# A change to a kernel

A Trainium2 kernel in Tile. Each change is traced through the code before it is run; then its result is given, and at the end why.

## The inputs

From the reference program:

~~~python
D_MODEL = 1024
BATCH = 1
SEQ = 256
DEPTH = 2
N_MIXERS = 3
SSD_EXPAND = 2
SSD_D_INNER = SSD_EXPAND * D_MODEL
SSD_HEADDIM = 64
SSD_N_HEADS = SSD_D_INNER // SSD_HEADDIM
SSD_N_GROUPS = 4
SSD_HEADS_PER_GROUP = SSD_N_HEADS // SSD_N_GROUPS
SSD_D_STATE = 128
SSD_CONV_WIDTH = 4
SSD_CHUNK = 128
SSD_CONV_DIM = SSD_D_INNER + 2 * SSD_N_GROUPS * SSD_D_STATE
SSD_IN_DIM = SSD_D_INNER + SSD_CONV_DIM + SSD_N_HEADS
MOBA_HEAD_DIM = 64
MOBA_N_HEADS = D_MODEL // MOBA_HEAD_DIM
MOBA_BLOCK = 256
MOBA_TOPK = 3
MOBA_Q_BLOCK = 128
CONV_KERNEL = 31
PEER_N_KEYS = 128
PEER_N_EXPERTS = PEER_N_KEYS * PEER_N_KEYS
PEER_HEADS = 8
PEER_TOPK = 16
PEER_QUERY_DIM = 256
PEER_HALF = PEER_QUERY_DIM // 2
PEER_TOKEN_BLOCK = 128
PLE_DIM = 256
LN_EPS = 1e-5
DEEPNORM_ALPHA = (2 * DEPTH) ** 0.25
DEEPNORM_BETA = (8 * DEPTH) ** -0.25
kernel_name = 'hybrid_ssd_moba_conformer_peer_deepnorm'
~~~

The reference program's inputs, by name, type and shape:

~~~text
x: float32 [1, 256, 1024]
p: float32 [2, 1, 256, 256]
ssd_w_in: float32 [1, 1024, 5152]
ssd_conv_w: float32 [1, 4, 3072]
ssd_conv_b: float32 [1, 3072]
ssd_dt_bias: float32 [1, 32]
ssd_a_log: float32 [1, 32]
ssd_d: float32 [1, 32]
ssd_norm_g: float32 [1, 2048]
ssd_w_out: float32 [1, 2048, 1024]
moba_w_qkv: float32 [1, 1024, 3072]
moba_w_out: float32 [1, 1024, 1024]
conv_w_pw1: float32 [0, 1024, 2048]
conv_b_pw1: float32 [0, 2048]
conv_w_dw: float32 [0, 31, 1024]
conv_b_dw: float32 [0, 1024]
conv_ln_g: float32 [0, 1024]
conv_ln_b: float32 [0, 1024]
conv_w_pw2: float32 [0, 1024, 1024]
peer_w_q: float32 [2, 1024, 2048]
peer_sub_keys: float32 [2, 8, 2, 128, 128]
peer_u: float32 [2, 16384, 1024]
peer_v: float32 [2, 16384, 1024]
ln_mix_g: float32 [2, 1024]
ln_mix_b: float32 [2, 1024]
ln_ffn_g: float32 [2, 1024]
ln_ffn_b: float32 [2, 1024]
ple_w_gate: float32 [2, 1024, 1024]
ple_w_proj: float32 [2, 256, 1024]
~~~

## The kernel

This version passes the check below. Parts that the changes do not touch are left out, as marked.

~~~python
from contextlib import ExitStack
import concourse.bass as bass
import concourse.tile as tile
from concourse import mybir
from concourse._compat import with_exitstack
F32 = mybir.dt.float32
F32R = mybir.dt.float32r
F16 = mybir.dt.float16
U32 = mybir.dt.uint32
AF = mybir.ActivationFunctionType
OP = mybir.AluOpType
AX = mybir.AxisListType.X
PSUM = bass.MemoryType.PSUM
DRAM = bass.MemoryType.DRAM
P = 128
T = 256
D = 1024
KD = D // P
LN_EPS = 1e-5
ALPHA = (2 * 2) ** 0.25
NEG = -1e30
PLAIN = range(6)
TAIL = 5
TURNS = (126, 127, 1, 2)
ORDER = (0, 4, 1, 5, 2, 6, 3, 7)
SPLIT = ((0, 0), (0, 1), (1, 0))
C_IDENT, C_IOTA, C_TRI, C_ALIBI, C_END = 0, 128, 256, 384, 896
P_CONVW, P_CONVB, P_D, P_NG, P_LN, P_ALOG, P_DTB, P_END = 0, 96, 120, 136, 152, 216, 248, 280
class Pace:
    def __init__(self, tc):
        self.tc = tc
        self.marks = ()
    def weave(self, main, side):
        done = 0
        for i, m in enumerate(main):
            m()
            want = len(side) * (i + 1) // len(main)
            with self.after(self.marks):
                while done < want:
                    if side[done]:
                        side[done]()
                    done += 1
    def after(self, marks):
        stack = ExitStack()
        for ins in marks:
            stack.enter_context(self.tc.issue_after(ins))
        return stack
class Net:
    def __init__(self, ctx, tc, dram):
        self.tc, self.nc, self.dram = tc, tc.nc, dram
        nc = self.nc
        pool = lambda name, **kw: ctx.enter_context(tc.tile_pool(name=name, bufs=1, **kw))
        self.const = pool("const")
        self.state = pool("state")
        self.stream = pool("stream")
        self.ps = pool("ps", space=PSUM)
        self.scratch = pool("scratch", space=DRAM)
        self.uid = 0
        self.pace = Pace(tc)
        self.weave = self.pace.weave
        self.after = self.pace.after
        self.xT = self.state.tile([P, 2, KD, T], F32R, name="xT")
        self.norm_marks = {}
        self.x_m = self.scratch.tile([P, 2, D], F32, name="x_m")
        self.x_d = [self.scratch.tile([P, 2, D], F32, name=f"x_d{i}") for i in range(2)]
        self.pp_d = [self.scratch.tile([P, 2, D], F32, name=f"pp_d{i}") for i in range(2)]
    def constants(self, pool):
        nc = self.nc
        self.ident = self.const.tile([P, P], F32, name="ident")
        nc.sync.dma_start(self.ident, self.dram["consts"][:, C_IDENT:C_IOTA])
        self.params = pool.tile([P, P_END], F32, name="params")
        nc.sync.dma_start(self.params, self.dram["params"])
        self.mhalf = self.const.tile([P, 2], F32, name="mhalf")
        nc.vector.memset(self.mhalf, -0.5)
    def iotas(self, pool):
        c = pool.tile([P, P], F32, tag="bn", bufs=1, name="iota_c")
        self.nc.sync.dma_start(c, self.dram["consts"][:, C_IOTA:C_TRI])
        self.iota = self.const.tile([P, P], F16, name="iota")
        self.nc.scalar.copy(self.iota, c)
    def name(self, s):
        self.uid += 1
        return f"{s}_{self.uid}"
    def mm(self):
        return self.ps.tile([P, 512], F32, tag="mm", bufs=2, name=self.name("mm"))
    def acc(self):
        return self.ps.tile([P, 512], F32, tag="acc", bufs=4, name=self.name("acc"))
    def accs(self):
        return [[self.acc() for _ in range(2)] for _ in range(2)]
    def aux(self):
        return self.ps.tile([P, 512], F32, tag="aux", bufs=2, name=self.name("aux"))
    def raw(self):
        return self.stream.tile([P, 1024], F32, tag="raw", bufs=4, name=self.name("raw"))
    def split(self, hi, lo, src):
        a = self.nc.scalar.copy(hi, src)
        b = self.nc.vector.tensor_tensor(lo, src, hi.bitcast(F32), op=OP.subtract)
        return a.ins, b.ins
    def chunk(self, src, w=1024, parts=1, hl=None, after=()):
        raw = self.raw()
        if hl is None:
            hl = self.stream.tile([P, 2, 1024], F32R, tag="hl", bufs=4, name=self.name("hl"))
        n = w // parts
        for k in range(parts):
            r = slice(k * n, (k + 1) * n)
            dma = self.nc.sync.dma_start(raw[:, r], src[:, r])
            with self.after(after):
                hi, lo = self.split(hl[:, 0, r], hl[:, 1, r], raw[:, r])
            self.pace.marks = (dma.ins, hi, lo)
        return hl
    def plain(self, src):
        raw = self.raw()
        dma = self.nc.sync.dma_start(raw, src)
        self.pace.marks = (dma.ins,)
        return raw
    def mm3(self, out, lhs, rhs, start, stop):
        for i, (a, b) in enumerate(SPLIT):
            self.last_mm = self.nc.tensor.matmul(out, lhs(a), rhs(b), start=start and i == 0, stop=stop and i == 2).ins
    def stationary(self, out, hl, m=P, ks=range(KD)):
        for k in ks:
            self.mm3(out, lambda a: hl[:, a, k * m:(k + 1) * m], lambda b: self.xT[:, b, k, :],
                     k == 0, k == KD - 1)
    def halves(self, out, hl, ks=range(KD)):
        o = out.rearrange("p (b t) -> p b t", b=2)
        for k in ks:
            c = slice(k * P, (k + 1) * P)
            self.nc.tensor.matmul(o, hl[:, 0, c], self.xT[:, :, k, :], start=k == 0, stop=False)
            self.nc.tensor.matmul(out[:, :T], hl[:, 1, c], self.xT[:, 0, k, :], start=False, stop=k == KD - 1)
    def moving(self, out, hl, xk, first, last, c=slice(0, 512)):
        for k in range(2):
            self.mm3(out, lambda a: xk(a, k), lambda b: hl[:, b, k * 512 + c.start:k * 512 + c.stop],
                     first and k == 0, last and k == 1)
    def xk(self, kp, tb):
        return lambda a, k: self.xT[:, a, 2 * kp + k, tb * P:(tb + 1) * P]
    def load_xT(self, j):
        raw = self.xT32[:, 2 * j:2 * j + 2, :].rearrange("p k t -> p (k t)")
        self.nc.sync.dma_start(raw, self.dram["xT"][j])
        f = lambda a: self.xT[:, a, 2 * j:2 * j + 2, :].rearrange("p k t -> p (k t)")
        self.split(f(0), f(1), raw)
    def load_gb(self, gb, which):
        src = self.dram["ln"][which].rearrange("(o j) d -> o j d", o=1).to_broadcast([P, 2, D])
        self.nc.sync.dma_start(gb, src)
    def turn(self, x, tb, h):
        pt = self.mm().rearrange("p (k t) -> p k t", k=4)
        for k in range(4):
            self.nc.tensor.transpose(pt[:, k], x[:, tb, (4 * h + k) * P:(4 * h + k + 1) * P], self.ident)
        d = lambda a: self.xT[:, a, 4 * h:4 * h + 4, tb * P:(tb + 1) * P]
        return self.split(d(0), d(1), pt)[1]
    def ln_sums(self, tb, acc, x, dump, pool, scales=None):
        nc = self.nc
        sm = pool.tile([P, 6], F32, tag="ln_s", bufs=2, name=self.name("ln_s"))
        for h in range(2):
            v = x[:, tb, h * 512:(h + 1) * 512]
            a, scale, b = (v, ALPHA, acc[h]) if scales is None else (acc[h], scales[:, tb:tb + 1], v)
            nc.vector.scalar_tensor_tensor(v, a, scale, b, op0=OP.mult, op1=OP.add, accum_out=sm[:, h:h + 1])
        mean, neg, var = sm[:, 2:3], sm[:, 3:4], sm[:, 4:5]
        nc.vector.tensor_scalar(neg, sm[:, 0:1], sm[:, 1:2], -1.0 / D, op0=OP.add, op1=OP.mult)
        nc.vector.tensor_scalar(mean, sm[:, 0:1], sm[:, 1:2], 1.0 / D, op0=OP.add, op1=OP.mult)
        square = nc.scalar.activation(dump, x[:, tb, :], AF.Square, bias=neg, accum_out=var).ins
        return mean, var, square
    def ln_scale(self, tb, sums, x, gb, junks, keep=None, turns=True):
        nc = self.nc
        mean, var, square = sums
        junk = junks[:, tb]
        for h in range(2):
            c = slice(h * 512, (h + 1) * 512)
            nc.vector.scalar_tensor_tensor(junk[:, c], x[:, tb, c], mean, gb[:, 0, c], op0=OP.subtract, op1=OP.mult)
        nc.vector.tensor_scalar(var, var, 1.0 / D, LN_EPS, op0=OP.mult, op1=OP.add)
        nc.gpsimd.tensor_tensor(var, var, self.mhalf[:, :1], op=OP.pow)
        for h in range(2):
            c = slice(h * 512, (h + 1) * 512)
            last = nc.vector.scalar_tensor_tensor(x[:, tb, c], junk[:, c], var, gb[:, 1, c], op0=OP.mult, op1=OP.add).ins
            if turns:
                last = self.turn(x, tb, h)
# ... lines 173 to 175 left out
    def layer_norm(self, tb, acc, x, gb, junks, dump, pool):
        self.ln_scale(tb, self.ln_sums(tb, acc, x, dump, pool), x, gb, junks, turns=False)
    def ple_load(self, i, pool):
        self.pT = pool.tile([P, 2, 2, T], F32R, tag="ce", bufs=4, name="pT")
        raw = self.raw()[:, :512]
        self.nc.sync.dma_start(raw, self.dram["pT"][i])
        f = lambda a: self.pT[:, a].rearrange("p k t -> p (k t)")
        self.split(f(0), f(1), raw)
        tile = lambda: pool.tile([P, 2, 1024], F32R, tag="ac", bufs=4, name=self.name("ppw"))
        self.ppw = [self.chunk(self.dram["w_pp"][i, h], hl=tile()) for h in range(2)]
    def end_mixer(self, i, accs, x, gb, dump, pool, last, lhs, scales=None):
        for tb in range(2):
            for n, (h, kp, hl, tbs) in enumerate(last):
                if tb not in tbs:
                    continue
                final = not any(h == q[0] for q in last[n + 1:])
                first = scales is not None and not any(h == q[0] for q in last[:n])
                self.moving(accs[tb][h], hl, lhs(kp, tb), first, final)
        junks = pool.tile([P, 2, D], F32, tag="nhl", bufs=2, name="junks")
        sums = [self.ln_sums(tb, accs[tb], x, dump, pool, scales) for tb in range(2)]
        self.ln_scale(0, sums[0], x, gb, junks, self.x_d[i])
        self.pr = pool.tile([P, 2, D], F32, tag="ac", bufs=4, name="pr")
        def project(tb, h):
            pp = self.aux() if h == 0 else self.acc()
            self.moving(pp, self.ppw[h], lambda a, k: self.pT[:, a, k, tb * P:(tb + 1) * P], True, True)
            c = slice(h * 512, (h + 1) * 512)
            self.nc.scalar.copy(self.pr[:, tb, c], pp)
            self.nc.sync.dma_start(self.pp_d[i][:, tb, c], self.pr[:, tb, c])
        for tb, h in ((0, 0), (1, 0), (0, 1)):
            project(tb, h)
        self.ln_scale(1, sums[1], x, gb, junks, self.x_d[i], turns=False)
        self.turn(x, 1, 0)
        project(1, 1)
        last = self.turn(x, 1, 1)
        self.norm_marks[1] = self.norm_marks[1][:1] + (last,)
    def ssd(self):
        nc, dram = self.nc, self.dram
        with self.tc.tile_pool(name="ssd", bufs=1) as pool:
            self.pool = pool
            self.xT32 = pool.tile([P, KD, T], F32, name="xT32")
            w_dt = pool.tile([P, 256], F32, name="w_dt")
            nc.sync.dma_start(w_dt, dram["w_dt"])
            self.load_xT(0)
            for j in range(1, 4):
                self.load_xT(j)
            self.first = self.chunk(dram["w_xbc"][16])
            self.constants(pool)
            self.ones = pool.tile([P, P], F32, name="ones")
            nc.vector.memset(self.ones, 1.0)
            self.tri = pool.tile([P, P], F32, name="tri")
            nc.sync.dma_start(self.tri, dram["consts"][:, C_TRI:C_ALIBI])
            x = pool.tile([P, 2, D], F32, name="xn")
            self.grp, self.zs, self.ns, self.ys, self.ac, self.ce, self.sq, self.rs = ({} for _ in range(8))
            self.last = []
            ins = [self.ssd_in(g) for g in range(4)]
            zs = [self.ssd_z(g) for g in range(4)]
            ssm = [self.ssd_mix(g) for g in range(4)]
            norm = [self.ssd_norm(g) for g in range(4)]
            out = [self.ssd_out(g, x) for g in range(4)]
            seg = [[lambda g=g, c=c, k=k: self.ssd_seg(g, c, slice(4 * k, 4 * k + 4)) for c in range(2) for k in range(2)]
                   for g in range(4)]
            decay = self.ssd_decay(pool, w_dt)
            self.weave(ins[0], decay)
            rows = [lambda g=g: self.ssd_rows(g) for g in range(4)]
            self.weave(ins[1], [lambda: self.iotas(pool)] + rows[:2] + seg[0] + rows[2:] + seg[1])
            exp = [lambda g=g: self.ssd_exp(g) for g in range(4)]
            self.weave(zs[0] + zs[1], seg[2] + exp[:1] + seg[3] + ssm[0][:7] + exp[1:] + ssm[0][7:])
            self.ssd_silu(0)
            self.ssd_silu(1)
            def load():
                nc.sync.dma_start(x, dram["x"].rearrange("(b p) d -> p b d", p=P))
                for tb in range(2):
                    nc.scalar.activation(x[:, tb], x[:, tb], AF.Copy, scale=ALPHA)
            def roots():
                pq = self.aux()
                with self.after((self.last_mm,)):
                    self.ssd_sums(3, pq)
                self.ssd_root(3, pq)
            self.weave(ins[2] + out[0], norm[0] + ssm[1][:4] + [load] + ssm[1][4:])
            self.weave(ins[3] + zs[2], norm[1] + ssm[2])
            self.ssd_silu(2)
            gb = pool.tile([P, 2, D], F32, tag="ac", bufs=4, name="gb")
            self.weave(zs[3], [lambda: self.load_gb(gb, 0), lambda: self.ple_load(0, pool)])
            self.ssd_silu(3)
            self.weave(out[1], norm[2] + ssm[3])
            self.weave(out[2], norm[3] + [roots])
            self.weave(out[3], [])
            dump = pool.tile([P, D], F32, tag="y", bufs=2, name="dump")
            self.end_mixer(0, self.oacc, x, gb, dump, pool, self.last,
                           lambda kp, tb: lambda a, k: self.ns[3][:, a, 2 * kp + k, tb * P:(tb + 1) * P], self.rs[3])
    def ssd_decay(self, pool, w):
        nc, prm = self.nc, self.params
        t = lambda shape, name: pool.tile(shape, F32, name=name)
        pd = self.mm()
        for k in range(KD):
            nc.tensor.matmul(pd[:32, :T], w[:, 32 * k:32 * k + 32], self.xT32[:, k, :], start=k == 0, stop=k == KD - 1)
        tmp = pool.tile([P, 4, 2, 32], F32, name="dt_tmp")
        x, e, s, s2 = (tmp[:, k] for k in range(4))
        ax, q = s2, e
        V, S = nc.vector, nc.scalar
        ea = t([P, 32], "ea")
        self.dt = t([P, 2, 32], "dt_n")
        self.acum = t([P, 2, 32], "acum")
        self.dtd = t([P, 32], "dtd")
        dta = t([P, 2, 32], "dta")
        rows = t([32, T], "acum_r")
        def start():
            V.tensor_copy(rows, pd[:32, :T])
            pt = self.aux()[:, :64].rearrange("p (c h) -> p c h", c=2)
            for c in range(2):
                nc.tensor.transpose(pt[:, c, :], rows[:, c * P:(c + 1) * P], self.ident[:32, :32])
            V.tensor_tensor(x, pt, prm[:, None, P_DTB:P_END].to_broadcast([P, 2, 32]), op=OP.add)
            V.scalar_tensor_tensor(ax, x, -1.0, x, op0=OP.mult, op1=OP.max)
            S.activation(e, ax, AF.Exp, scale=-1.0)
            S.activation(ea, prm[:, P_ALOG:P_DTB], AF.Exp)
        def series():
            V.tensor_scalar(s, e, 2.0, None, op0=OP.add)
            V.reciprocal(s, s)
            V.tensor_tensor(s, s, e, op=OP.mult)
            V.tensor_tensor(s2, s, s, op=OP.mult)
            V.tensor_scalar(q, s2, 1.0 / 19, None, op0=OP.mult)
        def horner(k):
            V.scalar_tensor_tensor(q, q, 1.0 / (2 * k + 1), s2, op0=OP.add, op1=OP.mult)
        def softplus():
            V.scalar_tensor_tensor(q, q, 1.0, s, op0=OP.add, op1=OP.mult)
            V.tensor_scalar(x, x, 0.0, None, op0=OP.max)
            V.scalar_tensor_tensor(self.dt, q, 2.0, x, op0=OP.mult, op1=OP.add)
            V.scalar_tensor_tensor(dta, self.dt, -1.0, ea[:, None, :].to_broadcast([P, 2, 32]), op0=OP.mult, op1=OP.mult)
        def sums():
            pr = self.aux()
            for c in range(2):
                nc.tensor.matmul(pr[:32, c * P:(c + 1) * P], dta[:, c, :], self.tri, start=True, stop=True)
            V.tensor_copy(rows, pr[:32, :T])
            self.rows = self.scratch.tile([32, T], F32, name="rows_d")
            nc.sync.dma_start(self.rows, rows)
            pa = self.aux()
            nc.tensor.matmul(pa[:, :64], self.tri, dta.rearrange("p c h -> p (c h)"), start=True, stop=True)
            nc.tensor.matmul(pa[:, 64:96], self.ones, dta[:, 0, :], start=True, stop=True)
            V.tensor_copy(self.acum, pa[:, :64].rearrange("p (c h) -> p c h", c=2))
            V.tensor_tensor(self.dtd, pa[:, 64:96], self.acum[:, 0, :], op=OP.subtract)
        return [start, None, series] + [lambda k=k: horner(k) for k in range(8, 0, -1)] + [softplus, sums]
    def tl(self, shape, tag, bufs, dt=F32):
        return self.pool.tile(shape, dt, tag=tag, bufs=bufs, name=self.name(tag))
    def conv(self, dst, hl, c):
        nc, prm = self.nc, self.params
        pc = self.mm()
        self.stationary(pc[:, :T], hl)
        raw = self.tl([P, T], "cv_raw", 2)
        y = self.tl([P, T], "cv_y", 2)
        w = lambda k: prm[:, P_CONVW + 4 * c + k:P_CONVW + 4 * c + k + 1]
        nc.scalar.copy(raw, pc[:, :T])
        nc.scalar.activation(y, pc[:, :T], AF.Identity, bias=prm[:, P_CONVB + c:P_CONVB + c + 1], scale=w(3))
        for k in range(3):
            d = 3 - k
            nc.vector.scalar_tensor_tensor(y[:, d:], raw[:, :T - d], w(k), y[:, d:], op0=OP.mult, op1=OP.add)
        self.last_silu = nc.scalar.activation(dst, y, AF.Silu).ins
    def ssd_in(self, g):
        def step(j):
            if j == 0:
                self.grp[g] = (self.tl([P, T], "bf", 2), self.tl([P, T], "cf", 2), self.tl([P, 4, T], "xs", 2))
            b, c, xs = self.grp[g]
            n, dst = ((16 + g, b), (20 + g, c))[j] if j < 2 else (4 * g + j - 2, xs[:, j - 2, :])
            self.conv(dst, self.first if g + j == 0 else self.chunk(self.dram["w_xbc"][n]), n)
        return [lambda j=j: step(j) for j in range(6)]
    def ssd_z(self, g):
        def step(j):
            if j == 0:
                self.zs[g] = self.tl([P, 4, T], "z", 2)
            pz = self.mm()
            if 4 * g + j in PLAIN:
                raw = self.plain(self.dram["w_z"][4 * g + j])
                for k in range(KD):
                    self.nc.tensor.matmul(pz[:, :T], raw[:, k * P:(k + 1) * P], self.xT32[:, k, :],
                                          start=k == 0, stop=k == KD - 1)
            else:
                self.stationary(pz[:, :T], self.chunk(self.dram["w_z"][4 * g + j]))
            self.nc.scalar.copy(self.zs[g][:, j, :], pz[:, :T])
        return [lambda j=j: step(j) for j in range(4)]
    def ssd_silu(self, g):
        with self.after((self.last_exp,)):
            self.nc.scalar.activation(self.zs[g], self.zs[g], AF.Silu)
    def ssd_rows(self, g):
        ac = self.ac[g] = self.tl([P, 8, 2, P], "ac", 4)
        self.nc.sync.dma_start(ac, self.rows[8 * g:8 * g + 8].rearrange("(o h) (c l) -> o h c l", o=1, c=2)
                               .to_broadcast([P, 8, 2, P]))
        self.ce[g] = self.tl([P, 8, P], "ce", 4)
    def ssd_seg(self, g, c, hs):
        nc, ac = self.nc, self.ac[g]
        if c == 1:
            nc.scalar.copy(self.ce[g][:, hs, :], ac[:, hs, 1, :])
        for h in range(hs.start, hs.stop):
            v, b = ac[:, h, c, :], self.acum[:, c, 8 * g + h:8 * g + h + 1]
            nc.vector.tensor_scalar(v, v, b, 0.0, op0=OP.subtract, op1=OP.min)
    def ssd_exp(self, g):
        nc, ac = self.nc, self.ac[g]
        with self.after((self.last_silu,)):
            if g == 0:
                nc.scalar.activation(self.dtd, self.dtd, AF.Exp)
            nc.scalar.activation(self.ce[g], self.ce[g], AF.Exp)
            self.last_exp = nc.scalar.activation(ac, ac, AF.Exp).ins
        if g == 0:
            nc.vector.tensor_tensor(self.dtd, self.dtd, self.dt[:, 0, :], op=OP.mult)
    def ssd_mix(self, g):
        nc, prm = self.nc, self.params
        hs = slice(8 * g, 8 * g + 8)
        v = {}
        def turn(px, c):
            for j in range(4):
                nc.tensor.transpose(px[:, j * P:(j + 1) * P], v["xs"][:, j, c * P:(c + 1) * P], self.ident)
        def scaled(px, tag, bufs, factor):
            x = self.tl([P, 8, 64], tag, bufs)
            nc.vector.tensor_tensor(x, px.rearrange("p (h q) -> p h q", h=8), factor.to_broadcast([P, 8, 64]), op=OP.mult)
            return x
        def enter():
            v["bf"], v["cf"], v["xs"] = self.grp[g]
            p, px = self.aux(), self.aux()
            with self.after((self.last_mm,)):
                for c in range(2):
                    sl = slice(c * P, (c + 1) * P)
                    nc.tensor.matmul(p[:, sl], v["bf"][:, sl], v["cf"][:, sl], start=True, stop=True)
                nc.tensor.transpose(p[:, T:T + P], v["bf"][:, :P], self.ident)
                if g:
                    self.ssd_sums(g - 1, p[:, 384:388])
                turn(px, 0)
            if g:
                self.ssd_root(g - 1, p[:, 384:388])
            v["bn"] = self.tl([P, P], "bn", 1)
            nc.scalar.copy(v["bn"], p[:, T:T + P])
            v["xe"] = scaled(px, "xe", 1, self.dtd[:, hs, None])
            v["x", 0] = scaled(px, "xd", 4, self.dt[:, 0, hs, None])
            v["cb"] = self.tl([P, 2, P], "cbm", 2)
            nc.vector.tensor_tensor(v["cb"], p[:, :T].rearrange("p (c l) -> p c l", c=2),
                                    self.tri[:, None, :].to_broadcast([P, 2, P]), op=OP.mult)
        def weights(c):
            e = self.ac[g][:, :, c, :]
            nc.vector.tensor_tensor(e, e, v["cb"][:, c:c + 1, :].to_broadcast([P, 8, P]), op=OP.mult)
        def carry():
            px, pst = self.aux(), self.aux()
            with self.after((self.last_mm,)):
                nc.tensor.matmul(pst, v["bn"], v["xe"].rearrange("p h q -> p (h q)"), start=True, stop=True)
                turn(px, 1)
            v["x", 1] = scaled(px, "xd", 4, self.dt[:, 1, hs, None])
            v["st"] = self.tl([P, 512], "st", 2)
            nc.scalar.copy(v["st"], pst)
        def decayed():
            ce = self.ce[g]
            nc.vector.tensor_tensor(ce, ce, v["cf"][:, None, P:].to_broadcast([P, 8, P]), op=OP.mult)
        def heads():
            y = self.ys[g] = self.tl([P, 4, T], "y", 2)
            py = [self.aux().rearrange("p (j c l) -> p j c l", j=2, c=2) for _ in range(2)]
            lanes = lambda j: [(2 * j + k, py[j // 2][64 * k:64 * k + 64, j % 2]) for k in range(2)]
            with self.after((self.last_mm,)):
                for j in range(4):
                    for c in range(2):
                        for h, o in lanes(j):
                            nc.tensor.matmul(o[:, c], v["x", c][:, h, :], self.ac[g][:, h, c, :], start=True, stop=c == 0)
                    for h, o in lanes(j):
                        nc.tensor.matmul(o[:, 1], v["st"][:, 64 * h:64 * h + 64], self.ce[g][:, h, :], start=False, stop=True)
            for j in range(4):
                nc.vector.scalar_tensor_tensor(y[:, j, :], v["xs"][:, j, :], prm[:, P_D + 4 * g + j:P_D + 4 * g + j + 1],
                                               py[j // 2][:, j % 2].rearrange("p c l -> p (c l)"), op0=OP.mult, op1=OP.add)
        return [enter, lambda: weights(0), None, carry, lambda: weights(1), decayed, None, heads]
    def ssd_norm(self, g):
        nc, prm = self.nc, self.params
        def gate(j):
            y = self.ys[g][:, j, :]
            nc.vector.tensor_tensor(y, y, self.zs[g][:, j, :], op=OP.mult)
            if j == 0:
                self.ns[g] = self.tl([P, 2, 4, T], "nhl", 2, F32R)
                self.sq[g] = self.tl([P, T], "sq", 2)
                nc.scalar.activation(self.sq[g], y, AF.Square)
            else:
                t = self.tl([P, T], "sqt", 2)
                nc.scalar.activation(t, y, AF.Square)
                nc.gpsimd.tensor_tensor(self.sq[g], self.sq[g], t, op=OP.add)
            n, gain = self.ns[g], prm[:, P_NG + 4 * g + j:P_NG + 4 * g + j + 1]
            hi = n[:, 0, j, :]
            nc.scalar.activation(hi, y, AF.Identity, scale=gain)
            nc.vector.scalar_tensor_tensor(n[:, 1, j, :], y, gain, hi.bitcast(F32), op0=OP.mult, op1=OP.subtract)
        return [lambda j=j: gate(j) for j in range(4)]
    def ssd_sums(self, g, pq):
        for tb in range(2):
            self.nc.tensor.matmul(pq[:, 2 * tb:2 * tb + 2], self.sq[g][:, tb * P:(tb + 1) * P], self.ones[:, :2],
                                  start=True, stop=True)
    def ssd_root(self, g, pq):
        nc = self.nc
        rs = self.rs[g] = self.tl([P, 2], "rs", 2)
        nc.vector.tensor_scalar(rs, pq[:, 0:4:2], 1.0 / 512, LN_EPS, op0=OP.mult, op1=OP.add)
        nc.gpsimd.tensor_tensor(rs, rs, self.mhalf, op=OP.pow)
    def ssd_out(self, g, x):
        def step(kp, h):
            hl = self.chunk(self.dram["w_so"][(2 * g + kp) * 2 + h])
            if kp + h == 0:
                self.oacc = self.accs()
            if g == 3:
                self.last.append((h, kp, hl, (0, 1)))
                return
            for tb in range(2):
                acc = self.oacc[tb][h]
                self.moving(acc, hl, lambda a, k: self.ns[g][:, a, 2 * kp + k, tb * P:(tb + 1) * P], kp == 0, kp == 1)
                if kp:
                    v = x[:, tb, h * 512:(h + 1) * 512]
                    self.nc.vector.scalar_tensor_tensor(v, acc, self.rs[g][:, tb:tb + 1], v, op0=OP.mult, op1=OP.add)
        return [lambda kp=kp, h=h: step(kp, h) for kp in range(2) for h in range(2)]
    def value_head(self):
        acc = [self.acc() for _ in range(2)]
        hls = [self.chunk(self.dram["w_v"][kp], after=self.norm_marks[1]) for kp in range(4)]
        for kp in range(4):
            self.moving(acc[0], hls[kp], self.xk(kp, 0), kp == 0, kp == 3)
        self.head = (acc, hls)
    def moba(self):
        nc, dram = self.nc, self.dram
        with self.tc.tile_pool(name="moba", bufs=1) as pool:
            self.pool = pool
            alibi = pool.tile([P, 2, T], F32, name="alibi")
            v = pool.tile([P, 2, D], F32, name="v")
            ks = {}
            def value(h):
# ... lines 494 to 503 left out
                for tb in range(2):
                    nc.scalar.copy(v[:, tb, h * 512:(h + 1) * 512], acc[tb])
            qs = {}
            halves = (range(KD // 2), range(KD // 2, KD))
            def project(into, n):
                p, hl = self.mm(), self.chunk(dram["w_qk"][n])
                def half(i):
                    self.halves(p, hl, halves[i])
                    if i:
                        t, low = self.tl([P, T], "qk"[n % 2], 2), self.tl([P, T], "low", 2)
                        into[n // 2] = t
                        nc.scalar.copy(low, p[:, T:])
                        nc.vector.tensor_tensor(t, p[:, :T], low, op=OP.add)
                return half
# ... lines 518 to 521 left out
            def softmax(j, psc):
                lg, mx, sm = self.tl([P, 2, 2, T], "lg", 2), self.tl([P, 2, 2], "mx", 2), self.tl([P, 2, 2], "sm", 2)
                for h2 in range(2):
                    slope = 2.0 ** (-8.0 * (2 * j + h2 + 1) / 16)
                    for tb in range(2):
                        w = (tb + 1) * P
                        src = psc[h2][:, (T, 0)[tb]:(T, 0)[tb] + w]
                        nc.vector.scalar_tensor_tensor(lg[:, h2, tb, :w], alibi[:, tb, :w], 8.0 * slope, src,
                                                       op0=OP.mult, op1=OP.add)
                for h2 in range(2):
# ... lines 532 to 540 left out
                for tb in range(2):
                    l = lg[:, :, tb, :(tb + 1) * P]
                    nc.vector.tensor_tensor(l, l, sm[:, :, tb, None].to_broadcast([P, 2, (tb + 1) * P]), op=OP.mult)
                probs[j] = lg
            def meet(vj, sj):
# ... lines 546 to 548 left out
                with self.after((self.last_mm,)):
                    if pt:
                        for n, (tb, sb) in enumerate(((0, 0), (1, 0), (1, 1))):
                            for h2 in range(2):
                                cs = slice(vj * P + 64 * h2, vj * P + 64 * h2 + 64)
                                ins = nc.tensor.matmul(banks[tb][64 * h2:64 * h2 + 64, 384:], v[:, sb, cs], pt[h2][:, n],
                                                       start=sb == 0, stop=sb == tb)
                    if sj is not None:
                        for tb in range(2):
                            w = (tb + 1) * P
                            for h2 in range(2):
                                r = slice(64 * h2, 64 * h2 + 64)
                                ins = nc.tensor.matmul(banks[h2][:, (T, 0)[tb]:(T, 0)[tb] + w], qs[sj][r, tb * P:w],
                                                       ks[sj][r, :w], start=True, stop=True)
                if pt:
# ... lines 564 to 566 left out
                    for tb in range(2):
                        c = slice(tb * P, tb * P + P)
                        self.split(a[:, 0, vj % 2, c], a[:, 1, vj % 2, c], banks[tb][:, 384:])
                if sj is not None:
                    softmax(sj, banks)
                return (ins.ins,)
            def turns(j):
                lg = probs[j]
                pt = [self.aux()[:, :384].rearrange("p (b t) -> p b t", b=3) for _ in range(2)]
                with self.after((self.last_mm,)):
                    for h2 in range(2):
                        for b, (tb, sb) in enumerate(((0, 0), (1, 0), (1, 1))):
                            ins = nc.tensor.transpose(pt[h2][:, b, :], lg[:, h2, tb, sb * P:(sb + 1) * P], self.ident)
                probs[j] = {}
                for h2 in range(2):
                    probs[j][h2] = self.tl([P, 3, P], "pt", 3)
                    nc.scalar.copy(probs[j][h2], pt[h2])
                return (ins.ins,)
            lhs = lambda kp, tb: lambda a, k: at[kp][:, a, k, tb * P:(tb + 1) * P]
            outs = {}
            def out(kp, h, tbs=(0, 1)):
                if (kp, h) not in outs:
                    outs[kp, h] = self.chunk(dram["w_mo"][kp * 2 + h])
                for tb in tbs:
                    self.moving(oacc[tb][h], outs[kp, h], lhs(kp, tb), kp == 0, False)
            value(0)
            with self.after(self.pace.marks):
# ... lines 594 to 609 left out
            for j in range(8):
# ... lines 611 to 634 left out
                if j == 4:
                    gb = pool.tile([P, 2, D], F32, tag="ac", bufs=4, name="gb")
                    with self.after(self.pace.marks):
                        self.load_gb(gb, 2)
                        x = pool.tile([P, 2, D], F32, name="x")
# ... lines 640 to 644 left out
            dump = pool.tile([P, D], F32, tag="lg", bufs=2, name="dump")
            self.end_mixer(1, oacc, x, gb, dump, pool, last, lhs)
    def peer(self, i):
        nc, dram = self.nc, self.dram
        with self.tc.tile_pool(name=f"peer{i}", bufs=1) as pool:
# ... lines 650 to 658 left out
            def query(hc):
# ... lines 660 to 663 left out
                if hc < 4:
                    with self.after(self.pace.marks[:1]):
                        c = slice(4 * hc * P, (4 * hc + 4) * P)
                        nc.sync.dma_start(keys.rearrange("p c n -> p (c n)")[:, c], dram["keys"][i][:, c])
                qs[hc] = s2[:, 2048 + 256 * (hc % 4):2304 + 256 * (hc % 4)]
                low = s2[:, 3072 + 256 * (hc % 4):3328 + 256 * (hc % 4)]
                nc.scalar.copy(low, pq[:, T:])
                nc.vector.tensor_tensor(qs[hc], pq[:, :T], low, op=OP.add)
            def score(hc):
                q = qs[hc]
                pss = self.aux()[:, :T].rearrange("p (b n) -> p b n", b=2)
                for tb in range(2):
                    nc.tensor.matmul(pss[:, tb], q[:, tb * P:(tb + 1) * P], keys[:, hc, :], start=True, stop=True)
                nc.scalar.copy(sc[:, :, hc, :], pss)
            ofs = [4096]
            def small(*shape, dt=F32):
                n = 1
                for d in shape:
                    n *= d
                v = s3[:, ofs[0]:ofs[0] + n]
                ofs[0] += n
                if dt != F32:
                    v = v.bitcast(dt)
                names = "abc"[:len(shape)]
                return v.rearrange(f"p ({' '.join(names)}) -> p {' '.join(names)}",
                                   **{n: d for n, d in zip(names, shape)})
# ... lines 690 to 702 left out
            ranks = small(64).bitcast(F16).rearrange("p (i k) -> p i k", k=8)
            route.append(lambda: nc.scalar.copy(ranks, self.iota[:, :16, None].to_broadcast([P, 16, 8])))
            def top16(src, vals, idx):
                nc.vector.max(vals[:, :8], src)
                nc.vector.max_index(idx[:, :8], vals[:, :8], src)
                nc.vector.match_replace(out=src, in_to_replace=vals[:, :8], in_values=src, imm_value=-3e38)
                nc.vector.max(vals[:, 8:], src)
                nc.vector.max_index(idx[:, 8:], vals[:, 8:], src)
            def combine(tb):
                nc.vector.tensor_copy(if16[tb], i16[tb])
                v = v16[tb].rearrange("p (h c) k -> p h c k", c=2)
                cand = sc[:, tb].rearrange("p c n -> p (c n)").rearrange("p (h i j) -> p h i j", h=8, i=16)
                nc.vector.tensor_tensor(cand, v[:, :, 0, :, None].to_broadcast([P, 8, 16, 16]),
                                        v[:, :, 1, None, :].to_broadcast([P, 8, 16, 16]), op=OP.add)
            def gates(tb):
                b, m = best[tb], mx[tb]
                nc.vector.tensor_scalar(pij[tb], pos[tb], 4, None, op0=OP.logical_shift_right)
                nc.vector.tensor_copy(ph16[tb][:, 0], pij[tb])
                nc.vector.tensor_scalar(pij[tb], pos[tb], 15, None, op0=OP.bitwise_and)
                nc.vector.tensor_copy(ph16[tb][:, 1], pij[tb])
                nc.vector.tensor_copy(m, b[:, :, 0:1])
                nc.vector.tensor_tensor(b, b, m.to_broadcast([P, 8, 16]), op=OP.subtract)
                nc.scalar.activation(b, b, AF.Exp)
                nc.vector.tensor_reduce(m, b, AX, OP.add)
                nc.vector.reciprocal(m, m)
                nc.vector.tensor_tensor(b, b, m.to_broadcast([P, 8, 16]), op=OP.mult)
            def lookup(tb, c):
                dead = sc[:, tb].rearrange("p c n -> p (c n)").bitcast(F16)
                eq, rep = (dead[:, 2048 * k:2048 * k + 2048].rearrange("p (n i k) -> p n i k", n=16, i=16) for k in range(2))
                ix = if16[tb].rearrange("p (h c) k -> p h c k", c=2)[:, :, c, :, None]
                for k in range(2):
                    nc.scalar.copy(rep[:, k::2], ix.to_broadcast([P, 8, 16, 8]))
                ps = ph16[tb][:, c].rearrange("p h (a k) -> p (h a) k", a=2)
                nc.vector.tensor_tensor(eq, ranks[:, None].to_broadcast([P, 16, 16, 8]),
                                        ps[:, :, None, :].to_broadcast([P, 16, 16, 8]), op=OP.is_equal)
                nc.vector.tensor_tensor(eq, eq, rep, op=OP.mult)
                for w in (8, 4, 2):
# ... lines 740 to 742 left out
            def turn(tb):
                pt = self.aux()[:, :384].rearrange("p (b t) -> p b t", b=3)
                f = lambda a: a.rearrange("p h k -> p (h k)")
                nc.tensor.transpose(pt[:, 0], f(sel[tb][:, 0]), self.ident)
                nc.tensor.transpose(pt[:, 1], f(sel[tb][:, 1]), self.ident)
                nc.tensor.transpose(pt[:, 2], f(best[tb]), self.ident)
                ts = slice(tb * P, (tb + 1) * P)
                twin = lambda a: a[:, :, None].to_broadcast([P, P, 2])
                nc.scalar.copy(i1T[:, ts], twin(pt[:, 0]))
                nc.scalar.copy(i2T[:, ts], twin(pt[:, 1]))
                nc.scalar.activation(g2[:, 0, ts], twin(pt[:, 2]), AF.Copy, scale=4096.0)
                nc.vector.scalar_tensor_tensor(g2[:, 1, ts], twin(pt[:, 2]), 4096.0, g2[:, 0, ts], op0=OP.mult, op1=OP.subtract)
            for hc in range(16):
                for tb in range(2):
# ... lines 757 to 770 left out
            def gelu(e):
                x = act[e // 32][:, e % 32:e % 32 + 4, :].rearrange("p e t -> p (e t)")
                nc.scalar.activation(x, x, AF.Gelu_apprx_tanh)
            def expert_in(e):
# ... lines 775 to 779 left out
                self.halves(pe, self.chunk(dram["u"][i, e]))
                nc.scalar.copy(act[e // 32][:, e % 32, :], pe[:, :T])
                copied = nc.scalar.copy(cur["low"][:, e % 2, :], pe[:, T:]).ins
                if e % 2:
                    both = act[e // 32][:, e % 32 - 1:e % 32 + 1, :]
# ... lines 785 to 789 left out
            def pairs(a):
                return a.rearrange("p t (n j) -> p t n j", j=2)
            def pick(half, tg):
                ts = slice(8 * tg, 8 * tg + 8)
                twins = lambda r, n: r[:, ts, None, :].to_broadcast([P, 8, n // 2, 2])
                every = lambda r, n: r.rearrange("p (n j) -> p n j", j=2)[:, None].to_broadcast([P, 8, n // 2, 2])
                oh2 = tl([P, 8, P], F16, "oh2", 4)
                nc.vector.tensor_tensor(pairs(oh2), every(self.iota, P), twins(i2T, P), op=OP.is_equal)
# ... lines 798 to 804 left out
            def spread(tgs):
                for n, tg in enumerate(tgs):
                    oh2, a2 = gw[tg]
                    pg = gw[tg] = (self.aux if n < 2 else self.mm)().rearrange("p (t e) -> p t e", t=8)
                    for t in range(8):
                        for k in range(2):
                            nc.tensor.matmul(pg[:, t, :], oh2[:, t], a2[:, k, t], start=k == 0, stop=k == 1)
            def weigh(half, tg):
                ts = slice(8 * tg, 8 * tg + 8)
                pg = gw.pop(tg)
                for a in range(2):
                    v = act[2 * half + a][:, :, ts]
                    nc.vector.scalar_tensor_tensor(v, pg[:, :, 32 * a:32 * a + 32].rearrange("p t e -> p e t"),
                                                   2.0 ** -12, v, op0=OP.mult, op1=OP.mult)
            def gating(half):
                steps = []
                for tg in range(0, 32, 4):
                    steps += [lambda k=k: pick(half, k) for k in range(tg, tg + 4)]
                    steps += [lambda tg=tg: spread(range(tg, tg + 4)), None]
                    steps += [lambda k=k: weigh(half, k) for k in range(tg, tg + 4)]
                return steps
            accs = []
            def expert_load(e, w=None, hl=None):
                w = tl([P, 2, T], F32R, "w", 3) if w is None else w
                self.split(w[:, 0, :], w[:, 1, :], act[e // 32][:, e % 32, :])
                return w, self.chunk(dram["v"][i, e], hl=hl)
            def expert_out(e, w, hl, tb):
                for h in range(2):
                    self.mm3(accs[tb][h], lambda a: w[:, a, tb * P:(tb + 1) * P],
                             lambda b: hl[:, b, h * 512:(h + 1) * 512], e == 0, e == 127)
            def expert(e):
                w, hl = expert_load(e)
                for tb in range(2):
                    expert_out(e, w, hl, tb)
# ... lines 839 to 845 left out
            first, second = gating(0), gating(1)
            self.weave([lambda e=e: expert_in(e) for e in range(2, 72)], route)
            self.weave([lambda e=e: expert_in(e) for e in range(72, 128)], first)
            accs += self.accs()
            second.insert(3, lambda: gelu(124))
            self.weave([lambda e=e: expert(e) for e in range(62)], second)
            self.weave([lambda e=e: expert(e) for e in range(62, 90)], [])
            res = tl([P, 4, 2, D], F32, "act1")
            x, gb0, gb1, pp = (res[:, k] for k in range(4))
# ... lines 855 to 858 left out
            def gate_load(n, tiles):
                pgw[divmod(n, 4)] = self.chunk(dram["w_pg"][i, n], hl=tiles[:, n % 4])
            self.weave([lambda e=e: expert(e) for e in range(90, 97)], [])
            tail = range(128 - TAIL, 128)
            wide = [tl([P, 4, 2, 1024], F32R, f"act{k}") for k in (0, 2)]
            self.weave([lambda e=e: expert(e) for e in range(97, 128 - TAIL)],
                       [lambda n=n: gate_load(n, wide[n // 4]) for n in ORDER[:12 - TAIL]])
            spare = [("w", 3)] * 3 + [("oh2", 4)] * 2 + [("a2", 4)] * 2
# ... lines 867 to 884 left out
            self.layer_norm(1, accs[1], x, gb0, gb1, junk[:, 0, 0], pool)
            def project(pg, tb, h, kps, c=slice(0, 512)):
                for kp in kps:
                    self.moving(pg[:, c], pgw[h, kp], self.xk(kp, tb), kp == 0, kp == 3, c)
            def gate(pg, tb, h, c=slice(0, 512)):
                gt = junk[:, 1, tb, h * 512 + c.start:h * 512 + c.stop]
                c, q = slice(h * 512 + c.start, h * 512 + c.stop), c
                nc.scalar.activation(gt, pg[:, q], AF.Sigmoid)
                nc.vector.tensor_tensor(gt, gt, pp[:, tb, c], op=OP.mult)
                nc.vector.tensor_tensor(x[:, tb, c], x[:, tb, c], gt, op=OP.add)
                if i == 1:
                    nc.sync.dma_start(dram["out"][tb * P:(tb + 1) * P, c], x[:, tb, c])
                else:
                    nc.sync.dma_start(self.x_m[:, tb, c], x[:, tb, c])
# ... lines 899 to 909 left out
            if i == 1:
                for q, c in ((pg[1], slice(0, 256)), (self.acc(), slice(256, 512))):
                    project(q, 1, 1, range(4), c)
                    gate(q, 1, 1, c)
# ... lines 914 to 921 left out
    def run(self):
        self.ssd()
        self.peer(0)
        self.moba()
        self.peer(1)
@with_exitstack
def hybrid_trunk(ctx: ExitStack, tc: tile.TileContext, **dram):
    Net(ctx, tc, dram).run()
def layout(inp):
# ... lines 931 to 933 left out
    def cols(w):
        k, n = w.shape
        return c(w.reshape(k // P, P, n // P, P).transpose(2, 1, 0, 3).reshape(n // P, P, k // P * P))
    def tiles(w, k_outer):
        k, n = w.shape
        t = w.reshape(k // 256, 2, P, n // 512, 512)
        t = t.transpose(0, 3, 2, 1, 4) if k_outer else t.transpose(3, 0, 2, 1, 4)
        return c(t.reshape(-1, P, 1024))
    def rowsT(a):
        t, k = a.shape
        return a.T.reshape(k // P, P, t).transpose(1, 0, 2)
# ... lines 945 to 947 left out
    out = {"x": c(x)}
    out["xT"] = c(rowsT(x).reshape(P, 4, 2 * T).transpose(1, 0, 2))
    out["w_z"] = cols(w_in[:, :2048])
    out["w_xbc"] = cols(w_in[:, 2048:5120])
    out["w_dt"] = c(w_in[:, 5120:].reshape(KD, P, 32).transpose(1, 0, 2).reshape(P, 256))
    out["w_so"] = tiles(f(inp["ssd_w_out"])[0], True)
    qk = np.stack([cols(qkv[:, :D]), cols(qkv[:, D:2 * D])], axis=1)
    out["w_qk"] = c(qk.reshape(16, P, 1024))
    out["w_v"] = tiles(qkv[:, 2 * D:], False)
    out["w_mo"] = tiles(f(inp["moba_w_out"])[0], True)
    out["w_q"] = np.stack([cols(f(inp["peer_w_q"])[i]) for i in range(2)])
    out["keys"] = c(f(inp["peer_sub_keys"]).reshape(2, 16, P, P).transpose(0, 3, 1, 2).reshape(2, P, 2048))
    u = f(inp["peer_u"]).reshape(2, P, P, KD, P)
    out["u"] = c(u.transpose(0, 1, 4, 3, 2).reshape(2, P, P, 1024))
    out["v"] = c(f(inp["peer_v"]).reshape(2, P, P, 1024))
    out["w_pg"] = np.stack([tiles(f(inp["ple_w_gate"])[i], False) for i in range(2)])
    out["w_pp"] = np.stack([tiles(f(inp["ple_w_proj"])[i], False) for i in range(2)])
    out["pT"] = np.stack([rowsT(f(inp["p"])[i, 0]).reshape(P, 512) for i in range(2)])
    lns = [(f(inp[f"ln_{k}_g"])[i], f(inp[f"ln_{k}_b"])[i]) for i in range(2) for k in ("mix", "ffn")]
# ... lines 967 to 985 left out
def kernel(**inputs):
    import concourse.bacc as bacc
    from concourse.bass_utils import run_bass_kernel_spmd
    data = layout(inputs)
    nc = bacc.Bacc("TRN2", target_bir_lowering=False, num_devices=1, dynamic_dma_scratch_size=4096)
    arrays, args = {}, {}
    for name, a in data.items():
        arrays[f"in_{name}"] = a
        args[name] = nc.dram_tensor(f"in_{name}", a.shape, mybir.dt.from_np(a.dtype), kind="ExternalInput").ap()
    args["out"] = nc.dram_tensor("out_0", (T, D), F32, kind="ExternalOutput").ap()
# ... lines 996 to 1000 left out
~~~

## The check

Each version is built for the chip and then run in the instruction-level simulator with its race detector on. The run must end, and the outputs must be finite and agree with the reference within bounds. A version can fail by a data race, a semaphore race, a deadlock, NaN or inf, wrong values, a read of memory that it has not written, or a refusal by the build. The simulator fills memory that was never written with NaN and refuses most reads of bytes that still belong to an earlier tile. Tile gives a tile its slot at its first write; tiles of one tag take their slots in the order in which the code first writes them, while other ready work may be reordered; a deadlock over slots is found when the kernel is built. The race detector takes semaphore waits and drains, with what follows from them, as order. Queue order serves between TensorE's matmuls and transposes, except in the row-tile case below; on another engine it does not order a compute instruction's write after an earlier compute instruction's read, whatever the distance. It also counts as data races, when nothing orders them, two engines on one PSUM bank and 32-partition quadrant, reads included; two matmuls from different row tiles of one tiling mode into one bank and quadrant; and two Pool instructions in which different Q7 cores both read or both write the same 16 partitions, the cores being counted from each operand's start partition. A wait on an engine's compute instruction covers its earlier compute instructions. Most reads of SBUF or PSUM bytes last written under another tensor's name are refused, padding included.

## Change 1, to the kernel above

~~~diff
--- before.py
+++ after.py
@@ -19,7 +19,7 @@
 LN_EPS = 1e-5
 ALPHA = (2 * 2) ** 0.25
 NEG = -1e30
-PLAIN = range(6)
+PLAIN = ()
 TAIL = 5
 TURNS = (126, 127, 1, 2)
 ORDER = (0, 4, 1, 5, 2, 6, 3, 7)
@@ -232,14 +232,16 @@
             ssm = [self.ssd_mix(g) for g in range(4)]
             norm = [self.ssd_norm(g) for g in range(4)]
             out = [self.ssd_out(g, x) for g in range(4)]
-            seg = [[lambda g=g, c=c, k=k: self.ssd_seg(g, c, slice(4 * k, 4 * k + 4)) for c in range(2) for k in range(2)]
-                   for g in range(4)]
+            seg = [[lambda g=g, c=c: self.ssd_seg(g, c) for c in range(2)] for g in range(4)]
             decay = self.ssd_decay(pool, w_dt)
             self.weave(ins[0], decay)
             rows = [lambda g=g: self.ssd_rows(g) for g in range(4)]
             self.weave(ins[1], [lambda: self.iotas(pool)] + rows[:2] + seg[0] + rows[2:] + seg[1])
             exp = [lambda g=g: self.ssd_exp(g) for g in range(4)]
-            self.weave(zs[0] + zs[1], seg[2] + exp[:1] + seg[3] + ssm[0][:7] + exp[1:] + ssm[0][7:])
+            for z, side in zip(zs[0] + zs[1], (seg[2][:1], seg[2][1:] + seg[3][:1], seg[3][1:], exp[:1] + ssm[0][:1],
+                                               ssm[0][1:2] + exp[1:2], ssm[0][3:4] + exp[2:3], ssm[0][4:6] + exp[3:],
+                                               ssm[0][7:])):
+                self.weave([z], side)
             self.ssd_silu(0)
             self.ssd_silu(1)
             def load():
@@ -359,13 +361,11 @@
         self.nc.sync.dma_start(ac, self.rows[8 * g:8 * g + 8].rearrange("(o h) (c l) -> o h c l", o=1, c=2)
                                .to_broadcast([P, 8, 2, P]))
         self.ce[g] = self.tl([P, 8, P], "ce", 4)
-    def ssd_seg(self, g, c, hs):
-        nc, ac = self.nc, self.ac[g]
+    def ssd_seg(self, g, c):
+        nc, v = self.nc, self.ac[g][:, :, c, :]
         if c == 1:
-            nc.scalar.copy(self.ce[g][:, hs, :], ac[:, hs, 1, :])
-        for h in range(hs.start, hs.stop):
-            v, b = ac[:, h, c, :], self.acum[:, c, 8 * g + h:8 * g + h + 1]
-            nc.vector.tensor_scalar(v, v, b, 0.0, op0=OP.subtract, op1=OP.min)
+            nc.scalar.copy(self.ce[g], v)
+        nc.vector.tensor_tensor(v, v, self.acum[:, c, 8 * g:8 * g + 8, None].to_broadcast([P, 8, P]), op=OP.subtract)
     def ssd_exp(self, g):
         nc, ac = self.nc, self.ac[g]
         with self.after((self.last_silu,)):
@@ -408,7 +408,8 @@
                                     self.tri[:, None, :].to_broadcast([P, 2, P]), op=OP.mult)
         def weights(c):
             e = self.ac[g][:, :, c, :]
-            nc.vector.tensor_tensor(e, e, v["cb"][:, c:c + 1, :].to_broadcast([P, 8, P]), op=OP.mult)
+            nc.vector.scalar_tensor_tensor(e, e, 1.0, v["cb"][:, c:c + 1, :].to_broadcast([P, 8, P]),
+                                           op0=OP.min, op1=OP.mult)
         def carry():
             px, pst = self.aux(), self.aux()
             with self.after((self.last_mm,)):
~~~

### Trace

**Step 1. The hunks in order.**
- `PLAIN = ()`: all 16 `ssd_z` tiles take the `chunk` branch (tags `raw` 4 and `hl` 4) instead of six taking `plain`.
- `seg`: two closures per group, by chunk `c`, instead of four.
- The `zs[0] + zs[1]` weave becomes eight weaves of one main each, with hand-picked sides.
- `ssd_seg(g, c)`: one `nc.scalar.copy` into `ce[g]` and one VectorE `tensor_tensor` subtract over [128, 8, 128]. The `min` with 0.0 is gone.
- `weights(c)`: `tensor_tensor` mult becomes `scalar_tensor_tensor` with `min` 1.0, then mult by `cb`.
- No semaphore, pool, tag or buffer count is edited.

**Step 2. Does anything lose a producer with `PLAIN = ()`?**
`self.xT32` is written by `load_xT(0..3)` and still read by `ssd_decay`'s eight matmuls. Only the six plain z projections lose it. For n = 0, `stationary(pz[:, :T], self.chunk(self.dram["w_z"][0]))` reads `hl[:, a, k*128:(k+1)*128]`, k = 0..7, so columns 0..1023 of each half, all written by `split` with w = 1024. The right side is `xT[:, b, k, :]`, both halves filled by `load_xT`. `SPLIT` runs (0,0), (0,1), (1,0): start only at k = 0, i = 0, and stop only at k = 7, i = 2. That is 24 matmuls in one group on one `mm` bank, 256 columns wide. n = 5 and n = 15 go the same way, and n = 6..15 did already. The product lacks only the low-times-low term, so precision stays close to fp32.

**Step 3. What does the chunk branch do to `last_mm` and the marks?**
`mm3` sets `self.last_mm` on every call, so after z step 3 it names that step's last matmul. `enter` then runs `with self.after((self.last_mm,))`, so its PE work queues behind an instruction traced before it. `chunk` sets `pace.marks = (dma.ins, hi, lo)`, and the weave puts side work behind those three, again all traced earlier. Every added edge runs from earlier to later trace order, so these edges alone close no cycle.

**Step 4. Is every side step run exactly once, and in order?**
`ssm[0]` is `[enter, weights0, None, carry, weights1, decayed, None, heads]`, indices 0 to 7. In a one-main weave, `want = len(side) * 1 // 1`, so all of a side runs.
- z0: seg2 c0. z1: seg2 c1, seg3 c0. z2: seg3 c1.
- z3: exp0, enter. z4: weights0, exp1. z5: carry, exp2.
- z6: `ssm[0][4:6]` = weights1, decayed; then exp3. z7: heads.

Indices 2 and 6 are `None` and are skipped. `zip` has eight mains and eight sides: the tuple counts seg2[:1], seg2[1:]+seg3[:1], seg3[1:], exp0+enter, weights0+exp1, carry+exp2, pair+exp3, heads. Nothing is dropped.

**Step 5. Do the reads still follow their writers?**
`enter` needs `dtd` after its Exp and its multiplication by `dt`; both are in exp0, just before. It also needs `grp[0]` from `ins[0]`. weights0 needs exp(ac[0]), also exp0. `decayed` needs exp(ce[0]), likewise. ac[1], ac[2] and ac[3] are exponentiated at z4, z5 and z6, and their `weights` come only in later weaves. Their segs are done by z2, before any of those exps. `last_exp` is exp3's, set before `ssd_silu(0)`, and `last_silu` exists from the convs in `ins[1]`. All is written before it is read.

**Step 6. Slots.**
`bn` (bufs 1) is first used by `iotas` in the `ins[1]` weave, then by `enter` at z3, the same order as before. `ac` and `ce` have four slots for four groups. `aux` (bufs 2): enter takes two, carry two, heads two; each pair is drained by copies or vector ops traced inside the same step. `raw` has four slots and each z tile takes one, released after its two split instructions. `hl` has four, released after 24 matmuls that wait on nothing from later side work. Does a z chunk ever need a slot whose release is traced after it? `self.first` was consumed by conv 0, and no other `hl` is held open here. `ns` uses `nhl`, a different tag. No slot cycle appears.

**Step 7. `ssd_seg` shapes and hazards.**
`v = ac[:, :, c, :]` is [128, 8, 128] with head step 256. `acum[:, c, 8g:8g+8, None].to_broadcast([P, 8, P])` gives each head's per-partition value over 128 columns; for g = 0, heads 0..7, for g = 3, heads 24..31. This equals the old `8 * g + h` index. The slice is of `acum` [P, 2, 32], so 8g+8 = 32 is in bounds. Two SBUF tensor inputs both start at partition 0, so the different-quadrant case does not arise. At c = 1 ScalarE reads `v`, then VectorE overwrites it: a cross-engine write after read that Tile's dependency tracking turns into a wait. `ce` [P, 8, P] is covered fully by the single copy, where two calls covered it before.

**Step 8. `weights` on the vector engine.**
`scalar_tensor_tensor(e, e, 1.0, cb broadcast, min, mult)` computes min(e, 1) * cb. The input, broadcast and output are three-dimensional; `dta` in `softplus` uses the same form with a broadcast in1. Output overlaps input element for element, and the op has two tensor sources, so the two-port copy order does not apply. All operands are fp32 in SBUF.

**Step 9. Is the moved clamp the same mathematics?**
Before: exp(min(d, 0)) * cb. After: min(exp(d), 1) * cb. Exp is monotone, so these agree even at a diagonal where rounding makes d slightly positive. Does every exponentiated element of `ac` pass a `weights`? Yes, c = 0 and c = 1 for each group, before `heads` reads it.

**Step 10. Overflow on the way.**
For l < s, d = acum[l] - acum[s] is positive, since `dta` is negative, and may reach the sum of |dta| over up to 127 steps. If that passes about 88, Exp gives +inf in fp32. Then min(inf, 1.0) = 1.0, and `cb`, multiplied by `tri` beforehand, is 0 there: 1 * 0 = 0. The order matters: min is op0, so inf * 0 never forms. No NaN arises and outputs stay finite. Whether inf appears at all depends on A_log and dt bias, whose values are not printed. Whether an inf in an intermediate tile counts as a failure is not settled by the printed lines either, since the check's stated demand is finite outputs. `ce` holds raw cumulative sums, at most 0, so its exp is at most 1.

**Step 11. PSUM and neighbours.**
The z group stays on `mm` tiles and the sides on `aux`, separate banks. No new matmul uses a partial row tile. Bank sharing between engines is unchanged.

**Step 12. Weighing.**
No certain fault is found. The riskiest new access is the Exp over the unclamped `ac`, whose elements with l < s may be inf; `op0=OP.min, op1=OP.mult` with 1.0 closes it as far as values go. The remaining risk is a finiteness test on intermediates. The forecast is a pass, with E the likeliest failure.

Verdict before the run: it passes the check (chance of passing: 72 in 100).

### Result

The version produced NaN or inf.

~~~text
NonfiniteError: dt.float32@ac_51_470_set:[[2048, 128], [1, 2048]]_acted has 2907 nonfinite elements, 1.1089324951171875%
~~~

## Trying a fix

Step 10 foresaw this overflow but left open whether it counts: the check refuses 2907 of 128 × 2048 elements, 1.1089%, in `ac_51` itself. The `min` with 1.0 in `weights` comes after `Exp`; `ssd_seg` must bound its differences by 0.0 before `ssd_exp` reads them.

~~~diff
--- before.py
+++ after.py
@@ -367,4 +367,5 @@
             nc.scalar.copy(self.ce[g], v)
         nc.vector.tensor_tensor(v, v, self.acum[:, c, 8 * g:8 * g + 8, None].to_broadcast([P, 8, P]), op=OP.subtract)
+        nc.vector.tensor_scalar(v, v, 0.0, None, op0=OP.min)
     def ssd_exp(self, g):
         nc, ac = self.nc, self.ac[g]
~~~

Every element of `ac` is now at most 0.0 before `Exp`, so its result stays near or below 1 and no inf is stored. The added instruction works in place on the same view, so Tile orders it between the subtract and the exponential; it takes no new tile or slot. The later `min` with 1.0 becomes a harmless bound. The remaining risk is a fault in the rearranged weaves that the early stop hid. Chance of passing: 89 in 100.

The patched version passed the check.

The run confirms that a bound of 0.0 on the differences before `Exp` cures the fault; the patched version was not run on a chip. The patch takes back only the move of the clamp: it adds one VectorE instruction for each group and chunk, eight in all, while one subtract still serves eight heads. The `min` with 1.0 in `weights` is now redundant; no run tested dropping it.

## Why change 1 failed

The deciding rule comes from the check and its message: an intermediate result must be finite too, even where a later instruction makes the value harmless. Before the change, `0.0, op0=OP.subtract, op1=OP.min` in `ssd_seg` kept each argument of the Exp over `ac` at or below 0.

On a chip the result would likely be right (not run). `op0=OP.min` with 1.0 turns +inf into 1 before the multiplication, and `cb` is already 0 there through `tri`.

The trace in hindsight. Step 10 reached the place and the arithmetic: "If that passes about 88, Exp gives +inf in fp32". It then left the case open on "the check's stated demand is finite outputs". That is the wrong turn: the printed check also lists "NaN or inf" among the failures without limiting it to outputs, which can cover an intermediate tile. The values of A_log and the dt bias are not printed, but the old clamp stood before the Exp although `tri` alone masks the elements with l < s, which was a sign that those differences could grow large.

Step 12 was right that `op0=OP.min, op1=OP.mult` closes the access only as far as values go, and it named a finiteness test on intermediates as the remaining risk. Its error was to weigh that risk too lightly and forecast a pass. Step 9's identity holds with inf allowed, but says nothing about whether the intermediate is finite. The counts in steps 4 and 7 hold.

To carry over. When a clamp is moved from before an Exp to after it, bound the Exp's argument over all elements, masked ones included, and count an overflow in the intermediate tile as a failure under a check that forbids inf on the way.
